# A change to a kernel

A Trainium2 kernel in raw Bass. Each change is traced through the code before it is run; then its result is given, and at the end why.

## The inputs

From the reference program:

~~~python
D_MODEL = 1024
BATCH = 1
SEQ = 256
DEPTH = 2
D_MIX = D_MODEL
DIFF_HEADS = 4
DIFF_QK_DIM = D_MIX // 16
DIFF_V_DIM = 2 * DIFF_QK_DIM
RET_HEADS = 4
RET_K_DIM = D_MIX // 16
RET_V_DIM = D_MIX // 8
D_FF = ((8 * D_MODEL // 3 + 255) // 256) * 256
Q_BLOCK = 128
RET_CHUNK = 128
NORM_EPS = 1e-6
HALF_STEP = 0.5
LAMBDA_INIT_STD = 0.1
DIFF_QK_W = DIFF_HEADS * 2 * DIFF_QK_DIM
DIFF_V_W = DIFF_HEADS * DIFF_V_DIM
RET_QK_W = RET_HEADS * RET_K_DIM
RET_V_W = RET_HEADS * RET_V_DIM
IN_COLS = 2 * DIFF_QK_W + DIFF_V_W + 2 * RET_QK_W + 2 * RET_V_W
OUT_ROWS = DIFF_V_W + RET_V_W
kernel_name = 'hymba_diffattn_retention_macaron'
_drawn_inputs = setup_inputs
def setup_inputs(seed: int = 0) -> dict:
    key = jax.random.key(seed)
    ks = jax.random.split(key, 20)
    f32 = jnp.float32
    def normal(k, shape, scale):
        return jax.random.normal(k, shape, f32) * scale
    def gain(k, shape):
        return 1.0 + 0.02 * jax.random.normal(k, shape, f32)
    return {
        'x': normal(ks[0], (BATCH, SEQ, D_MODEL), 1.0),
        'norm_ffn1': gain(ks[1], (DEPTH, D_MODEL)),
        'w1_gate': normal(ks[2], (DEPTH, D_MODEL, D_FF), D_MODEL ** -0.5),
        'w1_up': normal(ks[3], (DEPTH, D_MODEL, D_FF), D_MODEL ** -0.5),
        'w1_down': normal(ks[4], (DEPTH, D_FF, D_MODEL), D_FF ** -0.5),
        'norm_mix': gain(ks[5], (DEPTH, D_MODEL)),
        'w_in': normal(ks[6], (DEPTH, D_MODEL, IN_COLS), D_MODEL ** -0.5),
        'lambda_q1': normal(ks[7], (DEPTH, DIFF_QK_DIM), LAMBDA_INIT_STD),
        'lambda_k1': normal(ks[8], (DEPTH, DIFF_QK_DIM), LAMBDA_INIT_STD),
        'lambda_q2': normal(ks[9], (DEPTH, DIFF_QK_DIM), LAMBDA_INIT_STD),
        'lambda_k2': normal(ks[10], (DEPTH, DIFF_QK_DIM), LAMBDA_INIT_STD),
        'diff_subln': gain(ks[11], (DEPTH, DIFF_V_DIM)),
        'w_out': normal(ks[12], (DEPTH, OUT_ROWS, D_MODEL), OUT_ROWS ** -0.5),
        'norm_ffn2': gain(ks[13], (DEPTH, D_MODEL)),
        'w2_gate': normal(ks[14], (DEPTH, D_MODEL, D_FF), D_MODEL ** -0.5),
        'w2_up': normal(ks[15], (DEPTH, D_MODEL, D_FF), D_MODEL ** -0.5),
        'w2_down': normal(ks[16], (DEPTH, D_FF, D_MODEL), D_FF ** -0.5),
        'norm_final': gain(ks[17], (D_MODEL,)),
    }
def setup_inputs(seed=0):
    import zlib
    import numpy as np
    out = dict(_drawn_inputs(seed))
    spreads = {}
    factors = {'norm_ffn1': 3.58,
     'lambda_q2': 4.459,
     'diff_subln': 13.26,
     'norm_ffn2': 5.569,
     'norm_final': 8.251}
    for name, (base, spread) in spreads.items():
        noise = np.random.default_rng([zlib.crc32(name.encode()), seed]).standard_normal(out[name].shape)
        drawn = base * np.exp(spread * noise) if base else spread * noise
        out[name] = __import__('jax').numpy.asarray(drawn.astype(out[name].dtype))
    for name, factor in factors.items():
        out[name] = (out[name] * factor).astype(out[name].dtype)
    return out
~~~

## The kernel

This version passes the check below. Parts that the changes do not touch are left out, as marked.

~~~python
from contextlib import ExitStack
import numpy as np
import concourse.bass as bass
from concourse import mybir
F32 = mybir.dt.float32
F32R = mybir.dt.float32r
BF16 = mybir.dt.bfloat16
U16 = mybir.dt.uint16
ALU = mybir.AluOpType
ACT = mybir.ActivationFunctionType
P = 128
D, SEQ, DEPTH = 1024, 256, 2
TT = SEQ // P
# ... lines 14 to 17 left out
HEADS = 4
# ... lines 19 to 37 left out
SLOPES = [2.0 ** (-8.0 * (h + 1) / HEADS) for h in range(HEADS)]
LOG_DECAY = [float(np.log(1.0 - 2.0 ** (-5.0 - h))) for h in range(HEADS)]
# ... lines 40 to 42 left out
def build(nc, x_in, norm_ffn1, w1_gate, w1_up, w1_down, norm_mix, w_in, lam_q1, lam_k1, lam_q2, lam_k2,
          subln, w_out, norm_ffn2, w2_gate, w2_up, w2_down, norm_final, out):
    ctx = ExitStack()
    with ctx:
        def sb(name, shape, dt=F32):
            return ctx.enter_context(nc.sbuf_tensor(name, shape, dt))
        def sem(name):
            return ctx.enter_context(nc.semaphore(name))
# ... lines 51 to 53 left out
        x = sb("x", [P, TT, D])
        wide = sb("wide", [P, TT, D])
        xT_hi = sb("xT_hi", [P, KT, SEQ], F32R)
        xT_lo = sb("xT_lo", [P, KT, SEQ], F32R)
        aT_hi = sb("aT_hi", [P, 4, SEQ], F32R)
        aT_lo = sb("aT_lo", [P, 4, SEQ], F32R)
        gT = sb("gT", [P, 3 * DEPTH * KT])
        hid = sb("hid", [P, 1024])
        silu_g = hid[:, 0:512].rearrange("p (t n) -> p t n", t=TT)
        hidden = hid[:, 512:1024].rearrange("p (t n) -> p t n", t=TT)
        dv = sb("dv", [P, TT, 512])
        rqk = sb("rqk", [P, TT, 512])
        rv = sb("rv", [P, TT, 512])
        gate = sb("gate", [P, TT, 512])
        qT = sb("qT", [P, HEADS, SEQ])
        kT = sb("kT", [P, HEADS, SEQ])
        rT = sb("rT", [P, 4, SEQ])
        bias8 = sb("bias8", [P, HEADS, SEQ])
        decay = sb("decay", [P, HEADS, SEQ])
        ident = sb("ident", [P, P])
        probs_back = sb("probs_back", [P, 768])
        blocks = [kT[:, 2 * i:2 * i + 2, :].rearrange("p a n -> p (a n)").rearrange("p (q t k n) -> p q t k n", q=4, t=TT, k=2) for i in range(2)]
        hidT = qT[:, 2:4, :].rearrange("p a n -> p (a n)").rearrange("p (b t k n) -> p b t k n", b=4, t=TT, k=2)
        bounce = nc.dram_tensor("bounce", (2, P, 4, TT * 64), F32).ap()
        turn_bounce = nc.dram_tensor("turn_bounce", (6, P, 4, P), F32).ap()
        probs_bounce = nc.dram_tensor("probs_bounce", (2, P, 4, 192), F32).ap()
        last_blocks = kT[:, 0:2, :].rearrange("p a n -> p (a n)").rearrange("p (t q k n) -> p t q k n", t=TT, q=4, k=2)
        last_hidT = kT[:, 2:4, :].rearrange("p a n -> p (a n)").rearrange("p (b t k n) -> p b t k n", b=4, t=TT, k=2)
        last_bounce = nc.dram_tensor("last_bounce", (TT, P, 4, 64), F32).ap()
        lams = qT[:, 0:2, :].rearrange("p a (b n) -> p (a b) n", b=2)
        gsub2 = sb("gsub2", [P, DEPTH, V])
        gsub = sb("gsub", [P, V])
        st = sb("st", [P, 64])
        ssq, rstd, tmp = st[:, 0:2], st[:, 2:4], st[:, 4:8]
        neg_half = st[:, 8:12]
        lam_dot, lam_exp, neg_init, neg_lam = st[:, 12:16], st[:, 16:20], st[:, 20:22], st[:, 22:23]
        mx, nmx, sums, rec = (st[:, a:a + 8] for a in (24, 32, 40, 48))
        log_scale = st[:, 56:57]
        first_sq, half_eps = st[:, 57:61], st[:, 61:63]
        hn = sb("hn", [P, 48])
        end_sq, end_first, end_rstd = st[:, 57:61], st[:, 61:63], hn[:, 0:2]
        end_sum = hn[:, 2:4]
        h_ssq, h_tmp, h_rstd = hn[:, 0:16], hn[:, 16:32], hn[:, 32:48]
        junk = rT[:, :, :].rearrange("p a n -> p (a n)")
        dq_dk = wide
        gain_rows = rv[0:3 * DEPTH * KT, 0, 0:P]
        gain = gate[:, :, :].rearrange("p t n -> p (t n)")
        def z(h, c, a, b):
            o = ((h % 2) * 2 + c) * 384
            return wide[:, :, :].rearrange("p t n -> p (t n)")[:, o + a:o + b]
        def probsT(h, a, b):
            t = (qT, kT)[h % 2]
            return t[:, 2 * (h // 2):2 * (h // 2) + 2, :].rearrange("p a n -> p (a n)")[:, a:b]
        def turn_blocks(n):
            t = (rv, dv, wide)[n // 2][:, n % 2, 0:512]
            return t.rearrange("p (q i n) -> p q i n", q=4, i=4)
        def turn_back(n):
            t = dv[:, n % 2, :] if n >= 4 else hid[:, n % 2 * 512:(n % 2 + 1) * 512]
            return t.rearrange("p (b i n) -> p b i n", b=4, i=4)
# ... lines 113 to 118 stand in the diff
        acc = [ctx.enter_context(nc.psum_tensor(f"acc{i}", [P, 512], F32)) for i in range(4)]
        gu = [ctx.enter_context(nc.psum_tensor(f"gu{i}", [P, 512], F32)) for i in range(2)]
        tp = [ctx.enter_context(nc.psum_tensor(f"tp{i}", [P, 512], F32)) for i in range(2)]
        raw_loaded = [sem(f"raw_loaded{i}") for i in range(RAW)]
        x_loaded = [sem(f"x_loaded{i}") for i in range(TT)]
        x_half_loaded = [sem(f"x_half_loaded{i}") for i in range(TT)]
        gains_loaded, gT_psum, gT_done = sem("gains_loaded"), sem("gT_psum"), sem("gT_done")
        half_loaded = [sem(f"half_loaded{i}") for i in range(AHEAD)]
        hi_half, lo_half = sem("hi_half"), sem("lo_half")
        lam_sums = sem("lam_sums")
        lam_loaded, gain_loaded, out_stored = (sem(n) for n in ("lam_loaded", "gain_loaded", "out_stored"))
        consts_made, pool_steps, decay_exp, lam_steps, lam_exped = (sem(n) for n in ("consts_made", "pool_steps", "decay_exp", "lam_steps", "lam_exped"))
        hi_done = sem("hi_done")
        lo_done = sem("lo_done")
        slot_free = sem("slot_free")
        acc_ready, x_new, xg_done, sq_done, rstd_done, xT_psum, xT_hi_done, xT_lo_done = (
            sem(n) for n in ("acc_ready", "x_new", "xg_done", "sq_done", "rstd_done", "xT_psum", "xT_hi_done", "xT_lo_done"))
        rstd_tmp, normed, x_first_hi, half_sq_done, eps_added = sem("rstd_tmp"), sem("normed"), sem("x_first_hi"), sem("half_sq_done"), sem("eps_added")
        gu_ready, silu_done, hidden_done, aT_read = (sem(n) for n in ("gu_ready", "silu_done", "hidden_done", "aT_read"))
        blocks_done, rows_out, rows_in, dT_hi_done, dT_lo_done = (sem(n) for n in ("blocks_done", "rows_out", "rows_in", "dT_hi_done", "dT_lo_done"))
        last_blocks_done, hT_hi_done, hT_lo_done = (sem(n) for n in ("last_blocks_done", "hT_hi_done", "hT_lo_done"))
# ... lines 140 to 148 stand in the diff
        probsT_done, pv_ready, o_sq_done, o_rstd_done, o_done = (
            sem(n) for n in ("probsT_done", "pv_ready", "o_sq_done", "o_rstd_done", "o_done"))
        ret_ready, retT_done, ro_ready, ro_sq_done, ro_rstd_done, ro_done = (
            sem(n) for n in ("ret_ready", "retT_done", "ro_ready", "ro_sq_done", "ro_rstd_done", "ro_done"))
        head_tmp = sem("head_tmp")
        end_sq_done, end_steps, end_summed, end_rstd_done, end_scaled = (sem(n) for n in ("end_sq_done", "end_steps", "end_summed", "end_rstd_done", "end_scaled"))
        mT_psum, mT_hi_done, mT_lo_done = sem("mT_psum"), sem("mT_hi_done"), sem("mT_lo_done")
        layer_vals, scores_seen = sem("layer_vals"), sem("scores_seen")
        block = ctx.enter_context(nc.Block())
        PHASES = 3
        @block.sync
        def _(sp):
            sp.sem_inc(lo_done, RAW)
            def load_x(tt, half):
                cols = slice(half * 512, (half + 1) * 512)
                sp.dma_start(x[:, tt, cols], x_in[0, tt * P:(tt + 1) * P, cols]).then_inc((x_half_loaded, x_loaded)[half][tt], 16)
            load_x(0, 0)
            def load(layer, it, pos, srcs, n=PIECE):
                sp.wait_ge(lo_done, LP * layer + SLOTS * it + pos + 1)
                dst = raw[:, pos % RAW, 0:n]
                for half, src in enumerate(srcs):
                    if len(srcs[0].shape) == 3 and srcs[0].shape[1] == 4:
                        d = dst.rearrange("p (k g n) -> p k g n", k=4, g=2)[:, :, half, :]
                    else:
                        d = dst[:, half * n // 2:(half + 1) * n // 2]
                        if len(src.shape) == 3:
                            d = d.rearrange("p (k n) -> p k n", k=src.shape[1])
                    sp.dma_start(d, src).then_inc(raw_loaded[pos % RAW], 16)
            def ffn(layer, base, wg, wu, wd):
                def load_gu(it, pos, j):
                    for h in range(2):
                        rows = [w[layer, h * 512:(h + 1) * 512, bass.ds(j * CH, CH)].rearrange("(k p) n -> p k n", p=P)
                                for w in (wg, wu)]
                        load(layer, it, base + pos + h, rows)
                def load_first():
                    for pos in range(AHEAD):
                        sp.wait_ge(lo_done, LP * layer + pos + 1)
                        for part, loaded in enumerate((half_loaded, raw_loaded)):
                            dst = raw[:, pos, part * 1024:(part + 1) * 1024].rearrange("p (k g n) -> p k g n", k=2, g=2)
                            for g, w in enumerate((wg, wu)):
                                rows = slice(pos * 512 + part * 256, pos * 512 + (part + 1) * 256)
                                sp.dma_start(dst[:, :, g, :], w[layer, rows, 0:CH].rearrange("(k p) n -> p k n", p=P)).then_inc(loaded[pos], 16)
                            if (layer, pos, part) == (0, 0, 0):
                                load_x(1, 0)
                            if (layer, pos, part) == (0, 0, 1):
                                load_x(0, 1)
                                load_x(1, 1)
                def load_down(it, pos, j):
                    load(layer, it, base + pos, [wd[layer, bass.ds(j * CH + k * P, P), :] for k in range(2)])
                if base == 0:
                    load_first()
                else:
                    load_gu(0, 0, 0)
                load_gu(0, 2, 1)
                for n in (2, 3):
                    load_gu(0, 3 * n - 2, n)
                    load_down(0, 3 * n, n - 2)
                with sp.Fori(0, LOOPED) as it:
                    for u in range(2):
# ... lines 208 to 233 left out
        def _(pool):
# ... lines 235 to 250 left out
            nc.gpsimd.iota(decay[:, :, :], pattern=[[0, HEADS], [1, SEQ]], base=0, channel_multiplier=-1,
# ... lines 252 to 254 left out
            nc.gpsimd.affine_select(out=decay[:, :, :], in_=decay[:, :, :], compare_op=ALU.is_ge, fill=FAR, base=0,
                                    pattern=[[0, HEADS], [1, SEQ]], channel_multiplier=-1).then_inc(pool_steps, 1)
            for l in range(DEPTH):
                nc.gpsimd.memset(neg_init[:, l:l + 1], -LAM_INIT[l]).then_inc(pool_steps, 1)
            nc.gpsimd.iota(bias8[:, :, :], pattern=[[0, HEADS], [-1, SEQ]], base=P, channel_multiplier=1,
                           allow_small_or_imprecise_dtypes=True).then_inc(pool_steps, 1)
            pool.wait_ge(pool_steps, 6 + DEPTH)
            for h in range(HEADS):
                nc.gpsimd.tensor_scalar(bias8[:, h, :], bias8[:, h, :], -SLOPES[h] / SCALE, None, ALU.mult).then_inc(pool_steps, 1)
            pool.wait_ge(pool_steps, 6 + HEADS + DEPTH)
            nc.gpsimd.affine_select(out=bias8[:, :, :], in_=bias8[:, :, :], compare_op=ALU.is_ge, fill=MASKED, base=P,
                                    pattern=[[0, HEADS], [-1, SEQ]], channel_multiplier=1).then_inc(consts_made, 1)
# ... lines 267 to 291 left out
            def mixer_and_ffn2_entry(layer):
# ... lines 293 to 296 left out
                for pair in range(2):
                    head_factor(layer, pair, o_sq_done, 2 * layer + pair + 1, o_rstd_done)
                for tt in range(TT):
                    entry(3 * layer + 2, tt)
            for layer in range(DEPTH):
# ... lines 302 to 305 left out
                if layer == DEPTH - 1:
                    pool.wait_ge(ro_done, TT * DEPTH)
# ... lines 308 to 317 left out
        def _(act):
            def split_hi(layer, pos, it=0, n=PIECE):
                act.wait_ge(raw_loaded[pos % RAW], 32 * (LP // RAW * layer + 2 * it + pos // RAW + 1))
                act.wait_ge(slot_free, LP * layer + SLOTS * it + pos + 1)
                nc.scalar.activation(w_hi[:, pos % SLOTS, 0:n], raw[:, pos % RAW, 0:n], ACT.Copy).then_inc(hi_done, 1)
            def first_half_hi(layer, pos):
# ... lines 324 to 326 left out
                nc.scalar.activation(w_hi[:, pos % SLOTS, 0:1024], raw[:, pos % RAW, 0:1024], ACT.Copy).then_inc(hi_half, 1)
            def second_half_hi(layer, pos):
                act.wait_ge(raw_loaded[pos % RAW], 32 * (LP // RAW * layer + pos // RAW + 1))
                nc.scalar.activation(w_hi[:, pos % SLOTS, 1024:PIECE], raw[:, pos % RAW, 1024:PIECE], ACT.Copy).then_inc(hi_done, 1)
# ... lines 331 to 348 left out
            def xT_half(q, tt, half):
                act.wait_ge(xg_done, 4 * q + 2 * tt + half + 1)
                nc.scalar.activation(xT_hi[:, 4 * half:4 * half + 4, tt * P:(tt + 1) * P],
                                     wide[:, tt, half * 512:(half + 1) * 512].rearrange("p (k n) -> p k n", k=4), ACT.Copy).then_inc(xT_hi_done, 1)
# ... lines 353 to 359 left out
            def ffn(layer, f, base):
                i = 2 * layer + f
                s0, m0 = STEPS * i, (STEPS - 1) * i
                def silu(s_, tt, it, pos, par, guard=True):
                    banks = (gu, tp)[par]
# ... lines 365 to 381 left out
                def turned_hi(m, par, tt):
                    act.wait_ge(rows_in, 64 * m + 64)
                    nc.scalar.activation(aT_hi[:, 2 * par:2 * par + 2, tt * P:(tt + 1) * P].rearrange("p k (b n) -> p k b n", b=4),
                                         hidT[:, :, tt, :, :].rearrange("p b k n -> p k b n"), ACT.Copy).then_inc(dT_hi_done, 1)
# ... lines 386 to 395 left out
                def last_hi(tt):
                    act.wait_ge(last_in[tt], 64 * i + 64)
                    nc.scalar.activation(aT_hi[:, 0:2, tt * P:(tt + 1) * P].rearrange("p k (b n) -> p k b n", b=4),
                                         last_hidT[:, :, tt, :, :].rearrange("p b k n -> p k b n"), ACT.Copy).then_inc(hT_hi_done, 1)
# ... lines 400 to 408 left out
                    turned_hi(m - 1, 1 - par, 1)
                def pieces(it, *lots):
                    return lambda i: None if lots[i] is None else split_hi(layer, base + lots[i], it)
                if base:
                    split_hi(layer, base + 2)
                act.wait_ge(rstd_done, TT * (3 * layer + 2 * f) + TT)
                nxt = pieces(0, 3 if i else None, 4)
                silu(s0, 0, 0, 1, 0, False)
                nxt(0)
                silu(s0, 1, 0, 1, 0, False)
                nxt(1)
                send(m0, 0)
                step(s0 + 1, m0 + 1, 1, 0, 3, pieces(0, 5, 6, 7))
                for n in (2, 3):
                    step(s0 + n, m0 + n, n % 2, 0, 3 * n - 1, pieces(0, 3 * n + 2, 3 * n + 3, 3 * n + 4))
                with act.Fori(0, LOOPED) as it:
                    for u in range(2):
                        p_ = 14 + 3 * u
                        step(s0 + 2 * it + 4 + u, m0 + 2 * it + 4 + u, u, it, 11 + 3 * u, pieces(it, p_, p_ + 1, p_ + 2))
                n = STEPS - 1
                silu(s0 + n, 0, 0, 3 * n - 1, 0)
                split_hi(layer, base + FFN_PIECES - 1)
                fetch(m0 + n - 1, 1)
                send_last(0)
                ahead_after(layer, f, [0])
                silu(s0 + n, 1, 0, 3 * n - 1, 0)
                for tt in range(TT):
                    turned_hi(m0 + n - 1, 1, tt)
                fetch_last(0)
                send_last(1)
                ahead_after(layer, f, [1])
                act.wait_ge(aT_read, i + 1)
                last_hi(0)
                fetch_last(1)
                act.wait_ge(slot_free, SLOTS + LP * layer + base + FFN_PIECES - 2)
                last_hi(1)
            def head_squares(n, src, done):
                dst, half = h_ssq[:, 4 * n:4 * n + 4], n % 2
                for i in range(4):
                    ins = nc.scalar.activation(junk[:, (4 * half + i) * P:(4 * half + i + 1) * P], src[:, i * P:(i + 1) * P], ACT.Square, accum_out=dst[:, i:i + 1])
                ins.then_inc(done, 1)
            def mixer(layer):
                def read_proj(c, tt, dst, func=ACT.Copy):
                    if tt == 0:
                        act.wait_ge(proj_ready, PROJ * layer + c + 1)
                    else:
                        act.wait_ge(slot_free, SLOTS + LP * layer + MIX0 + (2 * c + 2 if c < PROJ - 1 else W0))
                    nc.scalar.activation(dst, gu[tt][:, :], func, scale=rstd[:, tt:tt + 1]).then_inc(proj_read, 1)
                def exps(h):
                    act.wait_ge(negmax_done, HEADS * layer + h + 1)
                    for t, (a, b) in enumerate(((0, 256), (256, 384))):
                        for c in range(2):
                            i = (h % 2) * 4 + 2 * t + c
                            ins = nc.scalar.activation(z(h, c, a, b), z(h, c, a, b), ACT.Exp, bias=nmx[:, i:i + 1],
                                                       accum_out=sums[:, i:i + 1])
                    ins.then_inc(exp_done, 1)
                def send_probs(pair):
                    act.wait_ge(probs_blocked, 4 * layer + 2 * pair + 2)
                    act.dma_start(probs_bounce[pair, :, :, :].rearrange("p q n -> p (q n)"),
# ... lines 468 to 481 stand in the diff
                def prep(pos, n=PIECE):
                    split_hi(layer, MIX0 + pos, 0, n)
                def send(n, done):
                    act.wait_ge(turned_blocks, 6 * layer + n + 1)
                    act.dma_start(turn_bounce[n, :, :, :].rearrange("p q n -> p (q n)"),
                                  turn_blocks(n).rearrange("p q i n -> p (q i n)")).then_inc(done, 16)
                def fetch(n, back, done):
                    for q in range(4):
                        act.dma_start(back[32 * q:32 * q + 32, :].rearrange("c (b n) -> c b n", n=P),
                                      turn_bounce[n:n + 2, :, q, :].rearrange("t (b c) n -> c (t b) n", b=4)).then_inc(done, 16)
                act.wait_ge(rstd_done, TT * (3 * layer + 1) + TT)
                prep(2)
                prep(3)
                read_proj(0, 0, rqk[:, 0, :])
                send(0, r_out)
                read_proj(0, 1, rqk[:, 1, :])
                send(1, r_out)
                prep(4)
                prep(5)
                read_proj(1, 0, dq_dk[:, 0, 0:512])
                act.wait_ge(r_out, 32 * (layer + 1))
                fetch(0, hid, r_in)
                prep(6)
                send(2, q_out)
                read_proj(1, 1, dq_dk[:, 1, 0:512])
                prep(7)
                send(3, q_out)
                read_proj(2, 0, dq_dk[:, 0, 512:1024])
                send(4, k_out)
                prep(8)
                read_proj(2, 1, dq_dk[:, 1, 512:1024])
                send(5, k_out)
                act.wait_ge(q_out, 32 * (layer + 1))
                act.wait_ge(r_turned, 2 * (layer + 1))
                fetch(2, hid, q_in)
                prep(9)
                read_proj(3, 0, gate[:, 0, :], ACT.Silu)
                act.wait_ge(k_out, 32 * (layer + 1))
                fetch(4, dv[:, :, :].rearrange("p t n -> p (t n)"), k_in)
                prep(10, PIECE // 2)
                prep(11, PIECE // 2)
                read_proj(3, 1, gate[:, 1, :], ACT.Silu)
                prep(12, PIECE // 2)
                prep(13, PIECE // 2)
                act.wait_ge(lam_sums, 7)
                own = bass.ds(2 * layer, 2)
                nc.scalar.activation(lam_exp[:, own], lam_dot[:, own], ACT.Exp).then_inc(lam_exped, 1)
# ... lines 529 to 536 stand in the diff
                for tt in range(TT):
                    act.wait_ge(ro_ready, 2 * layer + tt + 1)
                    head_squares(2 + tt, tp[tt], ro_sq_done)
# ... lines 540 to 551 stand in the diff
                act.wait_ge(pv_ready, 2 * layer + 1)
                head_squares(0, gu[0], o_sq_done)
                prep(16)
                act.wait_ge(pv_ready, 2 * layer + 2)
                head_squares(1, gu[1], o_sq_done)
                prep(17)
                mixed_hi(2, xT_hi[:, 4:6, :], tp[0], 2)
                ahead(layer, FFN2, [0])
                mixed_hi(3, xT_hi[:, 6:8, :], tp[1], 2)
                ahead(layer, FFN2, [1])
            for i, norm in enumerate((norm_ffn1, norm_mix, norm_ffn2)):
                act.dma_start(gain_rows[i * DEPTH * KT:(i + 1) * DEPTH * KT, :],
                              norm.rearrange("l (k p) -> (l k) p", p=P)).then_inc(gains_loaded, 16)
            act.wait_ge(pool_steps, 5)
            for h in range(HEADS):
                nc.scalar.activation(decay[:, h, :], decay[:, h, :], ACT.Exp, bias=log_scale, scale=LOG_DECAY[h]).then_inc(decay_exp, 1)
            def first_x_hi(tt, half, bank):
                act.wait_ge(gT_done, 1)
                act.wait_ge(xT_psum, tt + 2 * half + 1)
                for k in range(4):
                    kt = 4 * half + k
                    ins = nc.scalar.activation(xT_hi[:, kt, tt * P:(tt + 1) * P], bank[:, k * P:(k + 1) * P], ACT.Copy, scale=gT[:, kt:kt + 1])
                ins.then_inc(xT_hi_done, 1)
            def first_squares(tt, half):
                act.wait_ge((x_half_loaded, x_loaded)[half][tt], 16)
                nc.scalar.activation(junk.bitcast(BF16)[:, (2 * tt + half) * 512:(2 * tt + half + 1) * 512], x[:, tt, half * 512:(half + 1) * 512], ACT.Square, scale=D ** -0.5,
                                     accum_out=first_sq[:, 2 * tt + half:2 * tt + half + 1]).then_inc((half_sq_done, sq_done)[half], 1)
            act.sem_inc(xT_hi_done, 1)
            first_squares(0, 0)
            first_half_hi(0, 0)
            first_x_hi(1, 0, acc[0])
            second_half_hi(0, 0)
            first_squares(1, 0)
            first_x_hi(0, 1, tp[1])
            first_squares(0, 1)
            first_half_hi(0, 1)
            first_squares(1, 1)
            first_x_hi(1, 1, acc[1])
            second_half_hi(0, 1)
            split_hi(0, 2)
            split_hi(0, 3)
            for layer in range(DEPTH):
                ffn(layer, 0, 0)
                enter(3 * layer + 1)
                mixer(layer)
                enter(3 * layer + 2)
                ffn(layer, 1, FFN2)
                if layer < DEPTH - 1:
                    xT_parts(3 * layer + 3, 0)
                    squares(3 * layer + 3, 0)
                    xT_parts(3 * layer + 3, 1)
                    split_hi(layer, LP + 2)
                    squares(3 * layer + 3, 1)
            for tt in range(TT):
                for half in range(2):
                    cols = slice(half * 512, (half + 1) * 512)
                    act.wait_ge(x_new, 4 * 3 * DEPTH + 2 * tt + half + 1)
                    nc.scalar.activation(junk[:, half * 512:(half + 1) * 512], x[:, tt, cols], ACT.Square, scale=D ** -0.5,
                                         accum_out=end_sq[:, 2 * tt + half:2 * tt + half + 1]).then_inc(end_sq_done, 1)
            act.wait_ge(end_rstd_done, TT)
            act.wait_ge(xg_done, 4 * 3 * DEPTH + 4)
            nc.scalar.activation(x[:, 1, 512:1024], wide[:, 1, 512:1024], ACT.Copy, scale=end_rstd[:, 1:2]).then_inc(end_scaled, 1)
# ... lines 614 to 616 left out
        def _(dve):
# ... lines 618 to 652 left out
            def xT_parts(q, tt, col):
                def of(t, half):
                    return t[:, tt, half * 512:(half + 1) * 512].rearrange("p (k n) -> p k n", k=4)
                for half in range(2):
                    dve.wait_ge(xT_psum, 4 * q + 2 * tt + half + 1)
                    g = gT[:, bass.ds(col + 4 * half, 4)].unsqueeze(2).broadcast_to([P, 4, P])
                    nc.vector.tensor_tensor(of(wide, half), tp[half][:, :].rearrange("p (k n) -> p k n", k=4), g, ALU.mult).then_inc(xg_done, 1)
# ... lines 660 to 667 left out
            def ffn(layer, f, base):
                i = 2 * layer + f
                e0, m0 = 2 * STEPS * i, (STEPS - 1) * i
                def hide(e, tt, par, guard=None):
                    banks = (gu, tp)[par]
# ... lines 673 to 683 left out
                def turned_lo(m, par, tt):
                    dve.wait_ge(dT_hi_done, 2 * m + tt + 1)
                    ks = slice(2 * par, 2 * par + 2)
                    lo_of(aT_lo[:, ks, tt * P:(tt + 1) * P].rearrange("p k (b n) -> p k b n", b=4),
                          hidT[:, :, tt, :, :].rearrange("p b k n -> p k b n"),
                          aT_hi[:, ks, tt * P:(tt + 1) * P].rearrange("p k (b n) -> p k b n", b=4), dT_lo_done)
# ... lines 690 to 694 left out
                def last_lo(tt):
                    dve.wait_ge(hT_hi_done, 2 * i + tt + 1)
                    lo_of(aT_lo[:, 0:2, tt * P:(tt + 1) * P].rearrange("p k (b n) -> p k b n", b=4),
                          last_hidT[:, :, tt, :, :].rearrange("p b k n -> p k b n"),
                          aT_hi[:, 0:2, tt * P:(tt + 1) * P].rearrange("p k (b n) -> p k b n", b=4), hT_lo_done)
# ... lines 700 to 739 left out
            def mixer(layer):
# ... lines 741 to 750 left out
                def probs_to_blocks(h):
                    dve.wait_ge(probs_done, 2 * (HEADS * layer + h) + 2)
                    nc.vector.transpose(probs_blocks(h // 2)[:, :, h % 2, :, :].rearrange("p q i n -> p i q n"),
                                        z(h, 0, 0, 384).rearrange("p (i q n) -> p i q n", i=3, q=4)).then_inc(probs_blocked, 1)
                def biased_max(h):
                    dve.wait_ge(scores_ready, HEADS * layer + h + 1)
                    dve.sem_inc(scores_seen, 1)
                    dve.wait_ge(consts_made, 2)
                    for t, (a, b) in enumerate(((0, 256), (256, 384))):
                        for c in range(2):
                            i = (h % 2) * 4 + 2 * t + c
                            nc.vector.tensor_tensor_reduce(
                                out=z(h, c, a, b), in0=acc[2 * (h % 2) + c][:, a:b], in1=bias8[:, h, SEQ - (b - a):SEQ],
# ... lines 764 to 766 left out
                    dve.wait_ge(max_done, 4 * (HEADS * layer + h + 1))
                    nc.vector.tensor_scalar(nmx[:, hs], mx[:, hs], -1.0, None, ALU.mult).then_inc(negmax_done, 1)
                def probs(h):
                    hs = slice((h % 2) * 4, (h % 2) * 4 + 4)
                    g = HEADS * layer + h
# ... lines 772 to 785 left out
                def diff_norm(pair, src):
                    dve.wait_ge(o_rstd_done, 2 * layer + pair + 1)
                    for t in range(TT):
                        for hh in range(2):
                            i = 2 * t + hh
                            ins = nc.vector.scalar_tensor_tensor(
                                dv[:, t, (2 * pair + hh) * V:(2 * pair + hh + 1) * V], src[:, i * V:(i + 1) * V],
                                h_rstd[:, 4 * pair + i:4 * pair + i + 1], gsub[:, :], ALU.mult, ALU.mult)
# ... lines 794 to 808 left out
                for tt in range(TT):
                    turned(tt, r_in, rT[:, :, tt * P:(tt + 1) * P], r_turned)
# ... lines 811 to 813 left out
                for tt in range(TT):
                    turned(2 + tt, q_in, qT[:, :, tt * P:(tt + 1) * P], q_turned)
                dve.wait_ge(q_turned, 2 * layer + 2)
                dve.wait_ge(decay_exp, HEADS)
                for h in range(HEADS):
                    dve.wait_ge(ret_ready, HEADS * layer + h + 1)
                    nc.vector.tensor_tensor(retT(h, 0, SEQ), acc[h][:, 0:SEQ], decay[:, h, :], ALU.mult)
                    nc.vector.tensor_tensor(retT(h, SEQ, 384), acc[h][:, SEQ:384], decay[:, h, 0:P], ALU.mult).then_inc(retT_done, 1)
                prep(10, PIECE // 2)
                prep(11, PIECE // 2)
                for tt in range(TT):
                    turned(4 + tt, k_in, kT[:, :, tt * P:(tt + 1) * P], k_turned)
# ... lines 826 to 833 left out
                for pair in range(2):
                    for h in (2 * pair, 2 * pair + 1):
                        biased_max(h)
                    for h in (2 * pair, 2 * pair + 1):
# ... lines 838 to 840 left out
                for tt in range(TT):
                    dve.wait_ge(ro_rstd_done, 2 * layer + tt + 1)
                    dve.wait_ge(proj_read, 2 * PROJ * layer + 7 + tt)
                    for h in range(HEADS):
                        vs = slice(h * V, (h + 1) * V)
                        ins = nc.vector.scalar_tensor_tensor(rv[:, tt, vs], tp[tt][:, vs], h_rstd[:, 8 + 4 * tt + h:9 + 4 * tt + h],
                                                             gate[:, tt, vs], ALU.mult, ALU.mult)
                    ins.then_inc(ro_done, 1)
                prep(14)
                for tt in range(TT):
                    mixed_lo(tt, aT_lo[:, :, tt * P:(tt + 1) * P], aT_hi[:, :, tt * P:(tt + 1) * P], tp[tt])
# ... lines 852 to 855 left out
                mixed_lo(2, xT_lo[:, 4:6, :], xT_hi[:, 4:6, :], tp[0], 2)
                prep(17)
                mixed_lo(3, xT_lo[:, 6:8, :], xT_hi[:, 6:8, :], tp[1], 2)
# ... lines 859 to 863 left out
            nc.vector.tensor_tensor(xT_hi[:, 0:4, 0:P], tp[0][:, :].rearrange("p (k n) -> p k n", k=4),
# ... lines 865 to 872 left out
            first_x_lo(0, 0, tp[0], x_first_hi, 1)
# ... lines 874 to 876 left out
            first_x_lo(0, 1, tp[1], xT_hi_done, 3)
# ... lines 878 to 908 left out
        def _(pe):
# ... lines 910 to 915 left out
            def enter_T(q, tt):
                for half in range(2):
# ... lines 918 to 923 left out
                    for k in range(4):
                        c = (4 * half + k) * P
                        ins = nc.tensor.transpose(tp[half][:, k * P:(k + 1) * P], x[:, tt, c:c + P], ident[:, :])
# ... lines 927 to 1004 left out
            def ffn(layer, f, base):
# ... lines 1006 to 1008 left out
                def up(e, it, pos, tt, par, hook=None, guard=True, entry=None):
                    bank = (gu, tp)[par][tt]
# ... lines 1011 to 1013 left out
                def first_up():
# ... lines 1015 to 1018 left out
                    first_x_T(0, 1, tp[1])
# ... lines 1020 to 1038 left out
                def down(ready, it, pos, par, tt, **kw):
                    pe.wait_ge(*ready)
                    return add_rows(layer, it, tt, base + pos, aT_hi, aT_lo, 2 * par, **kw)
# ... lines 1042 to 1071 left out
            def mixer(layer):
                q = 3 * layer + 1
                n_read = 2 * PROJ * layer
                def block_of(c, tt, hook=None):
                    if c:
                        pe.wait_ge(proj_read, n_read + 2 * c - 1 + tt)
                    project(layer, 0, tt, MIX0 + 2 * c, 2 if c < PROJ - 1 else 4, proj_ready, hook, None if c else q)
                def transposes(dst, srcs, done):
                    for i, src in enumerate(srcs):
                        ins = nc.tensor.transpose(dst[:, i * P:(i + 1) * P], src, ident[:, :])
                    ins.then_inc(done, 1)
                def four(src):
                    return [src[:, i * P:(i + 1) * P] for i in range(4)]
                def scores(h):
                    for a, b, qt in ((0, SEQ, 1), (SEQ, 384, 0)):
                        for c in range(2):
                            rows = slice(c * QK, (c + 1) * QK)
                            ins = nc.tensor.matmul(acc[2 * (h % 2) + c][:, a:b], qT[rows, h, qt * P:(qt + 1) * P],
                                                   kT[rows, h, 0:b - a], start=True, stop=True)
                    ins.then_inc(scores_ready, 1)
                def causal(dst, done):
                    for cols, pairs in dst:
                        for i, (blk, vt) in enumerate(pairs):
                            ins = nc.tensor.matmul(cols, blk, vt, start=i == 0, stop=i == len(pairs) - 1)
                    ins.then_inc(done, 1)
                def diff_out(pair, bank):
                    todo = []
                    for t in range(TT):
                        for hh in range(2):
                            h = 2 * pair + hh
                            vs = slice(h * V, (h + 1) * V)
                            pairs = [(probsT(h, 256, 384), dv[:, 0, vs])] if t == 0 else \
                                [(probsT(h, 0, 128), dv[:, 0, vs]), (probsT(h, 128, 256), dv[:, 1, vs])]
                            todo.append((bank[:, (2 * t + hh) * V:(2 * t + hh + 1) * V], pairs))
                    causal(todo, pv_ready)
                block_of(0, 0, lambda: enter_T(q, 1))
                block_of(0, 1)
                for c in (1, 2):
                    block_of(c, 0)
                    block_of(c, 1)
                block_of(3, 0)
                pe.wait_ge(r_turned, 2 * layer + 2)
                for h in range(HEADS):
                    rows = slice((h % 2) * QK, (h % 2 + 1) * QK)
                    nc.tensor.matmul(acc[h][:, 0:SEQ], rT[rows, 2 + h // 2, 0:P], rT[rows, h // 2, :], start=True, stop=True)
                    nc.tensor.matmul(acc[h][:, SEQ:384], rT[rows, 2 + h // 2, P:SEQ], rT[rows, h // 2, P:SEQ],
                                     start=True, stop=True).then_inc(ret_ready, 1)
                block_of(3, 1)
                block_of(4, 0)
                pe.wait_ge(retT_done, HEADS * layer + 4)
                pe.wait_ge(q_turned, 2 * layer + 2)
                pe.wait_ge(k_turned, 2 * layer + 2)
                scores(0)
                scores(1)
                block_of(4, 1)
                for h in (2, 3):
                    pe.wait_ge(negmax_done, HEADS * layer + h - 1)
                    scores(h)
                def ret_out():
                    pe.wait_ge(proj_read, n_read + 10)
                    for t in range(TT):
                        todo = []
                        for h in range(HEADS):
                            vs = slice(h * V, (h + 1) * V)
                            pairs = [(retT(h, 0, 128), rv[:, 0, vs])] if t == 0 else \
# ... lines 1137 to 1146 stand in the diff
                def diff_of(pair):
# ... lines 1148 to 1154 stand in the diff
                diff_of(0)
                pe.wait_ge(mT_lo_done, 4 * layer + 2)
                add_rows(layer, 0, 1, MIX0 + W0, aT_hi, aT_lo, 0, first=True)
                diff_of(1)
                add_rows(layer, 0, 0, MIX0 + W0 + 1, aT_hi, aT_lo, 2)
                add_rows(layer, 0, 1, MIX0 + W0 + 1, aT_hi, aT_lo, 2, hook=lambda: diff_T(0))
                diff_T(1)
                for tt in range(TT):
                    for w in range(2):
                        pe.wait_ge(mT_lo_done, 4 * layer + w + 3)
                        if tt and w:
                            enter_T(q + 1, 0)
                        add_rows(layer, 0, tt, MIX0 + W0 + 2 + w, xT_hi, xT_lo, 4 + 2 * w, last=w == 1)
            pe.sem_inc(slot_free, SLOTS)
            def warm(n):
                for _ in range(n):
                    nc.tensor.transpose(gu[1][:, 0:P], ident[:, :], ident[:, :])
            pe.wait_ge(consts_made, 1)
            warm(16)
            pe.wait_ge(gains_loaded, 16 * 3)
            n = 3 * DEPTH * KT
            nc.tensor.transpose(gu[0][:, 0:n], gain_rows, ident[0:n, 0:n]).then_inc(gT_psum, 1)
            def first_x_T(tt, half, bank):
                pe.wait_ge((x_half_loaded, x_loaded)[half][tt], 16)
                for k in range(4):
                    c = (4 * half + k) * P
                    ins = nc.tensor.transpose(bank[:, k * P:(k + 1) * P], x[:, tt, c:c + P], ident[:, :])
                ins.then_inc(xT_psum, 1)
            first_x_T(0, 0, tp[0])
            warm(8)
            for layer in range(DEPTH):
                ffn(layer, 0, 0)
                mixer(layer)
                ffn(layer, 1, FFN2)
_INS = ['x', 'norm_ffn1', 'w1_gate', 'w1_up', 'w1_down', 'norm_mix', 'w_in', 'lambda_q1', 'lambda_k1', 'lambda_q2',
        'lambda_k2', 'diff_subln', 'w_out', 'norm_ffn2', 'w2_gate', 'w2_up', 'w2_down', 'norm_final']
def kernel(**inputs):
    import numpy as _np
    import concourse.bacc as _bacc
    from concourse import mybir as _mybir
    from concourse.bass_utils import run_bass_kernel_spmd as _run
    nc = _bacc.Bacc("TRN2", target_bir_lowering=False, num_devices=1)
    arrays, args = {}, []
    for name in _INS:
        a = _np.ascontiguousarray(inputs[name])
        arrays[f"in_{name}_dram"] = a
        args.append(nc.dram_tensor(f"in_{name}_dram", a.shape, _mybir.dt.from_np(a.dtype), kind="ExternalInput").ap())
    out = nc.dram_tensor("out_0_dram", (1, 256, 1024), _mybir.dt.float32, kind="ExternalOutput").ap()
    build(nc, *args, out)
    r = _run(nc, [arrays], core_ids=[0])
    return r.results[0]["out_0_dram"]
~~~

## The check

Each version is built for the chip and then run in the instruction-level simulator with its race detector on. The run must end, and the outputs must be finite and agree with the reference within bounds. A version can fail by a data race, a semaphore race, a deadlock, NaN or inf, wrong values, a read of memory that it has not written, or a refusal by the build. The simulator fills memory that was never written with NaN and refuses most reads of bytes that still belong to an earlier tile. The race detector takes semaphore waits and drains, with what follows from them, as order. Queue order serves between TensorE's matmuls and transposes, except in the row-tile case below; on another engine it does not order a compute instruction's write after an earlier compute instruction's read, whatever the distance. It also counts as data races, when nothing orders them, two engines on one PSUM bank and 32-partition quadrant, reads included; two matmuls from different row tiles of one tiling mode into one bank and quadrant; and two Pool instructions in which different Q7 cores both read or both write the same 16 partitions, the cores being counted from each operand's start partition. A wait on an engine's compute instruction covers its earlier compute instructions. Most reads of SBUF or PSUM bytes last written under another tensor's name are refused, padding included.

## Change 1, to the kernel above

~~~diff
--- before.py
+++ after.py
@@ -113,6 +113,8 @@
         def probs_blocks(pair):
             t = (dv, rqk)[pair]
             return t[:, :, :].rearrange("p t n -> p (t n)")[:, 0:768].rearrange("p (q h i n) -> p q h i n", q=4, h=2, i=3)
+        def probs_landed(pair):
+            return probs_back[:, :] if pair == 0 else hid[:, 0:768]
         def retT(h, a, b):
             t = (hid, probs_back)[h // 2]
             return t[:, (h % 2) * 384 + a:(h % 2) * 384 + b]
@@ -140,9 +142,10 @@
         last_out, last_in = [sem(f"last_out{i}") for i in range(TT)], [sem(f"last_in{i}") for i in range(TT)]
         proj_ready, proj_read = sem("proj_ready"), sem("proj_read")
         turned_blocks, probs_blocked = sem("turned_blocks"), sem("probs_blocked")
-        q_out, k_out, q_in, k_in, r_in, p_in = (sem(n) for n in ("q_out", "k_out", "q_in", "k_in", "r_in", "p_in"))
+        q_out, k_out, q_in, k_in, r_in = (sem(n) for n in ("q_out", "k_out", "q_in", "k_in", "r_in"))
         r_out = sem("r_out")
         p_out = [sem(f"p_out{i}") for i in range(2)]
+        p_in = [sem(f"p_in{i}") for i in range(2)]
         q_turned, k_turned, r_turned = (sem(n) for n in ("q_turned", "k_turned", "r_turned"))
         scores_ready, max_done, negmax_done, exp_done, rec_steps, probs_part, probs_done = (
             sem(n) for n in ("scores_ready", "max_done", "negmax_done", "exp_done", "rec_steps", "probs_part", "probs_done"))
@@ -468,14 +471,13 @@
                                   probs_blocks(pair).rearrange("p q h i n -> p (q h i n)")).then_inc(p_out[pair], 16)
                 def fetch_probs(pair):
                     act.wait_ge(p_out[pair], 16 * (layer + 1))
-                    act.wait_ge(probsT_done, HEADS * layer + 2 * pair)
                     for q in range(4):
-                        act.dma_start(probs_back[32 * q:32 * q + 32, :].rearrange("c (b n) -> c b n", b=4),
-                                      probs_bounce[pair, :, q, :].rearrange("(b c) n -> c b n", b=4)).then_inc(p_in, 16)
+                        act.dma_start(probs_landed(pair)[32 * q:32 * q + 32, :].rearrange("c (b n) -> c b n", b=4),
+                                      probs_bounce[pair, :, q, :].rearrange("(b c) n -> c b n", b=4)).then_inc(p_in[pair], 16)
                 def read_probsT(h):
-                    act.wait_ge(p_in, 64 * (2 * layer + h // 2 + 1))
+                    act.wait_ge(p_in[h // 2], 64 * (layer + 1))
                     nc.scalar.activation(probsT(h, 0, 384).rearrange("p (i b n) -> p i b n", i=3, b=4),
-                                         probs_back[:, :].rearrange("p (b h i n) -> p h i b n", b=4, h=2, i=3)[:, h % 2, :, :, :], ACT.Copy).then_inc(probsT_done, 1)
+                                         probs_landed(h // 2).rearrange("p (b h i n) -> p h i b n", b=4, h=2, i=3)[:, h % 2, :, :, :], ACT.Copy).then_inc(probsT_done, 1)
                 def mixed_hi(n, dst, src, k=4):
                     act.wait_ge(mT_psum, 4 * layer + n + 1)
                     nc.scalar.activation(dst, src[:, :].rearrange("p (k n) -> p k n", k=k), ACT.Copy).then_inc(mT_hi_done, 1)
@@ -529,8 +531,8 @@
                 read_proj(4, 0, rv[:, 0, :])
                 exps(0)
                 exps(1)
+                read_proj(4, 1, rv[:, 1, :])
                 prep(14)
-                read_proj(4, 1, rv[:, 1, :])
                 send_probs(0)
                 exps(2)
                 exps(3)
@@ -540,12 +542,12 @@
                 send_probs(1)
                 fetch_probs(0)
                 read_proj(5, 0, dv[:, 0, :])
-                for tt in range(TT):
-                    mixed_hi(tt, aT_hi[:, :, tt * P:(tt + 1) * P], tp[tt])
+                mixed_hi(0, aT_hi[:, :, 0:P], tp[0])
+                fetch_probs(1)
+                read_proj(5, 1, dv[:, 1, :])
+                mixed_hi(1, aT_hi[:, :, P:SEQ], tp[1])
                 read_probsT(0)
                 read_probsT(1)
-                fetch_probs(1)
-                read_proj(5, 1, dv[:, 1, :])
                 prep(15)
                 read_probsT(2)
                 read_probsT(3)
@@ -1137,10 +1139,9 @@
                                 [(retT(h, 128, 256), rv[:, 0, vs]), (retT(h, 256, 384), rv[:, 1, vs])]
                             todo.append((tp[t][:, vs], pairs))
                         causal(todo, ro_ready)
-                def ro_T():
-                    for tt in range(TT):
-                        pe.wait_ge(ro_done, 2 * layer + tt + 1)
-                        transposes(tp[tt], four(rv[:, tt, :]), mT_psum)
+                def ro_T(tt):
+                    pe.wait_ge(ro_done, 2 * layer + tt + 1)
+                    transposes(tp[tt], four(rv[:, tt, :]), mT_psum)
                 def diff_T(pair):
                     pe.wait_ge(o_done, 2 * layer + pair + 1)
                     transposes(tp[pair], [dv[:, tt, (2 * pair + k) * P:(2 * pair + k + 1) * P] for k in range(2) for tt in range(TT)], mT_psum)
@@ -1148,7 +1149,8 @@
                     pe.wait_ge(probsT_done, HEADS * layer + 2 * pair + 2)
                     diff_out(pair, gu[pair])
                 block_of(5, 0, ret_out)
-                block_of(5, 1, ro_T)
+                block_of(5, 1, lambda: ro_T(0))
+                ro_T(1)
                 pe.wait_ge(mT_lo_done, 4 * layer + 1)
                 add_rows(layer, 0, 0, MIX0 + W0, aT_hi, aT_lo, 0, first=True)
                 pe.wait_ge(proj_read, n_read + 12)
~~~

### Trace

1. The hunks, in order.
   - `probs_landed(pair)` is new: `probs_back` for pair 0, `hid[:, 0:768]` for pair 1.
   - `p_in` becomes two semaphores.
   - `fetch_probs` loses its `probsT_done` wait and targets `probs_landed`. `read_probsT` waits on `p_in[h // 2]` for `64 * (layer + 1)`.
   - `read_proj(4, 1, rv[:, 1, :])` moves before `prep(14)`.
   - The ACT tail becomes mixed_hi(0), fetch_probs(1), read_proj(5,1), mixed_hi(1), read_probsT(0), read_probsT(1), prep(15).
   - `ro_T` takes tt. `ro_T(0)` stays in the hook of block_of(5,1), and `ro_T(1)` follows the block.

2. Shapes and names. `hid` is [P, 1024] fp32 and `probs_back` is [P, 768]. The fetch slices 32 partitions and splits 768 into b=4, n=192, matching `probs_bounce[pair, :, q, :]` of [128, 192] split as (b=4, c=32). The read splits 768 as 4·2·3·32. The source is SBUF fp32 for a ScalarE copy, which is legal. The four DMAs fill partitions 0–127 and columns 0–767 of `hid` under its own name, so the read finds only written bytes. SBUF does not grow, and there is one more semaphore.

3. `p_in` counts. Each `fetch_probs(pair)` issues four DMAs of 16, so 64 per layer. Layer 0 waits for 64 and layer 1 for 128 on each semaphore. Both fetches can now be in flight together; would a shared count mislead? The Trainium skill's page on DMA warns of exactly that for two DMAs on one semaphore. Here each pair has its own. Pair 0's layer 1 DMAs are issued after ACT has passed 64 in layer 0, so the full count means all landed.

4. Does the fetch into `hid` overwrite live data? `retT(0)` and `retT(1)` occupy `hid[:, 0:768]`, written by DVE and read by PE in `ret_out`. Before the tail, ACT runs `act.wait_ge(ro_ready, 2 * layer + tt + 1)` for tt = 0, 1. The second wait, at 2 (layer 0) or 4 (layer 1), follows the t=1 matmuls and hence all reads of `retT`. PE itself waited on `retT_done` at 4 or 8, so DVE's writes are ordered too. DVE's reads of `hid` as the q turn-back precede `q_turned`, on which DVE waits before writing `retT`. The DMA write is closed against all three.

5. What went with the removed wait? For pair 1 it protected `probs_back` from being overwritten before read_probsT(0) and (1) had read it. Pair 1 no longer lands there. For pair 0 it waited for 0 or 4, the prior layer's copies. In layer 1, ACT has already waited on `pv_ready` 2 in layer 0, which PE raises after `probsT_done` 4, so those reads are complete. Current `retT(2)` and `retT(3)` reads of `probs_back` are covered by `ro_ready` as in step 4.

6. Later users of `hid`. FFN2's silu writes `hid[:, 0:512]` on ACT, and ACT queue order alone would not order that after read_probsT(2) and (3). But `diff_of(1)` waits for `probsT_done` 4 (layer 0), then raises `pv_ready` to 2, and ACT waits on that before `head_squares(1, gu[1], ...)`. This orders the write after the reads. DVE's `hidden` touches `hid[:, 512:768]`; the `hide` body is left out. DVE's chain must also pass through `o_rstd_done` for pair 1 in `diff_norm`, which follows `o_sq_done`, which follows that same `pv_ready`. Closed without the hidden line.

7. The swap of read_proj(4,1) and prep(14). The loops give SLOTS = 6 (two steps of three pieces per trip) and RAW = 3. prep(14) asks for `slot_free` at MIX0 + 15, that is nine mixer pieces consumed. read_proj(4,1) asks for SLOTS + MIX0 + 10, ten consumed, which block_of(4,1) supplies with pieces 8 and 9. That block follows scores(0) and (1), which need no later ACT work. DVE reaches its prep(14) only after the gated retention outputs. Counts remain 9 for read_proj(4,0) and 10 for (4,1). No cycle arises here.

8. PE and ACT around block 5, as a possible cycle. PE: block_of(5,0) with `ret_out` (proj_read 10), block_of(5,1) (proj_read 10) with `ro_T(0)` (ro_done 1), `ro_T(1)` (ro_done 2), add_rows (mT_lo_done 1), proj_read 12, diff_of(0). ACT: read_proj(5,0) gives 11 and mixed_hi(0) needs `mT_psum` 1 from the hook. fetch_probs(1) needs `p_out[1]`, already sent, and read_proj(5,1) needs MIX0 + W0 consumed, the end of block_of(5,1), and gives 12. mixed_hi(1) needs `mT_psum` 2 from `ro_T(1)`, which follows that block with no wait on ACT's later work. `ro_done` comes from DVE after Pool's factors, whose squares ACT issued earlier. Weight pieces 10–13 are prepared before all this. In layer 1 the same lines hold, with proj_read 24 and mT_psum 5 and 6. Every wait points backwards.

9. Is dv written too early by the advanced read_proj(5,1)? `dv[:, 1, 0:256]` is part of `probs_blocks(0)`, whose outgoing DMA is covered by `p_out[0]` in fetch_probs(0), before either dv write. Earlier k turn-back reads precede `k_turned`, which PE awaited before scores. DVE's transpose into dv precedes `probs_blocked`. diff_of(0) reads both halves only after proj_read 12.

10. PSUM banks. `ro_T(0)` writes tp[0] after DVE's gated read of it, while DVE may read tp[1], another bank. `ro_T(1)` writes tp[1] only after ro_done 2. ACT's squares of each bank precede the corresponding factor. mixed_lo reads follow `mT_hi_done` (the body is left out; the order 1, 2, 3, 4 is unchanged). gu[1] is read by read_proj(5,1) once the block is over; `diff_out(1, gu[1])` comes after proj_read 12. gu[0] likewise. The first add_rows writes acc after mT_lo_done 1, which DVE raises after its score reads.

11. `aT_hi` and the values. mixed_hi(0) writes columns 0:P and mixed_hi(1) P:SEQ, the same slices as the old loop. The tt=0 add_rows needs only 0:P. The weights, ordering of tags in `mT_psum` and accumulation starts are unaffected.

12. Weighing. The riskiest new access is the pair 1 DMA into `hid[:, 0:768]`. The `ro_ready` wait closes its front and the probsT_done to `pv_ready` chain closes its back. No cycle and no stale count was found. The remaining doubt lies in the left-out lines that might use `hid`, and in the hidden `project` and DVE lines. The forecast is a pass.

Verdict before the run: it passes the check (chance of passing: 88 in 100).

### Result

The version passed the check.

## Why change 1 passed

A near version failed with a semaphore race:

~~~text
SemaphoreRace: Activation (I-1360) waits for semaphore $164 p_in >= 64, which can be met by Activation (I-1342) (incremented it to 16), Activation (I-1343) (incremented it to 32), Activation (I-1344) (incremented it to 48), Activation (I-1345) (incremented it to 64) and also by Activation (I-1351) (incremented it to 80), Activation (I-1352) (incremented it to 96), Activation (I-1353) (incremented it to 112), Activation (I-1354) (incremented it to 128): on hardware the wait may pass after either.
~~~

From that version to this one:

~~~diff
--- before.py
+++ after.py
@@ -143,7 +143,8 @@
         proj_ready, proj_read = sem("proj_ready"), sem("proj_read")
         turned_blocks, probs_blocked = sem("turned_blocks"), sem("probs_blocked")
-        q_out, k_out, q_in, k_in, r_in, p_in = (sem(n) for n in ("q_out", "k_out", "q_in", "k_in", "r_in", "p_in"))
+        q_out, k_out, q_in, k_in, r_in = (sem(n) for n in ("q_out", "k_out", "q_in", "k_in", "r_in"))
         r_out = sem("r_out")
         p_out = [sem(f"p_out{i}") for i in range(2)]
+        p_in = [sem(f"p_in{i}") for i in range(2)]
         q_turned, k_turned, r_turned = (sem(n) for n in ("q_turned", "k_turned", "r_turned"))
         scores_ready, max_done, negmax_done, exp_done, rec_steps, probs_part, probs_done = (
@@ -473,7 +474,7 @@
                     for q in range(4):
                         act.dma_start(probs_landed(pair)[32 * q:32 * q + 32, :].rearrange("c (b n) -> c b n", b=4),
-                                      probs_bounce[pair, :, q, :].rearrange("(b c) n -> c b n", b=4)).then_inc(p_in, 16)
+                                      probs_bounce[pair, :, q, :].rearrange("(b c) n -> c b n", b=4)).then_inc(p_in[pair], 16)
                 def read_probsT(h):
-                    act.wait_ge(p_in, 64 * (2 * layer + h // 2 + 1))
+                    act.wait_ge(p_in[h // 2], 64 * (layer + 1))
                     nc.scalar.activation(probsT(h, 0, 384).rearrange("p (i b n) -> p i b n", i=3, b=4),
                                          probs_landed(h // 2).rearrange("p (b h i n) -> p h i b n", b=4, h=2, i=3)[:, h % 2, :, :, :], ACT.Copy).then_inc(probsT_done, 1)
~~~

The easiest place to break was the count behind `read_probsT(0)`. The change issues `fetch_probs(1)` before `read_probsT(0)`, so four DMAs into `probs_back` and four into `hid[:, 0:768]` can be in flight together. `p_in = [sem(f"p_in{i}") for i in range(2)]` and `act.wait_ge(p_in[h // 2], 64 * (layer + 1))` keep it right: pair 0's wait counts only pair 0's four increments of 16. Layer 1's fetch is issued after ACT has passed 64 on that semaphore, so batches never overlap on it.

The near version put all eight increments on one `p_in`. The message names the wait for 64 (I-1360), I-1342 to I-1345, which bring it to 64, and I-1351 to I-1354, which bring it to 128. Some of the later four could fill the count while a DMA of the first four was unfinished. That rule is in the message and in the Trainium skill's page on DMA, which asks for one semaphore per in-flight slot, so stale reads are a hazard on the chip too; that was not run there.

The landing in `hid` is safe because `act.wait_ge(ro_ready, 2 * layer + tt + 1)` for both tiles follows PE's last reads of `retT`. The removed `probsT_done` wait is replaced by the separate buffer within a layer, and by `pv_ready` between layers.

The trace in hindsight. The forecast was right, and for the right cause. Step 3 decided it: it asked whether a shared count could mislead with both fetches in flight, and closed that with the separate semaphores, 64 in layer 0 and 128 in layer 1. Steps 4 to 6 closed the new use of `hid` and the removed wait.

Step 7 inferred SLOTS = 6 and RAW = 3 from printed loops, since the definitions are left out. Steps 6 and 10 touched left-out bodies, `hide` and `mixed_lo`, and step 12 kept a doubt about other hidden users of `hid`. The pass settles those doubts for the checker, not for the chip.

To carry over. When a change moves a second batch of DMAs ahead of the wait for the first, check that no increment of the second can meet that wait unless it is ordered after the first batch's increments, and that the second batch's landing buffer has no reader left.
